# A change to a kernel

A Trainium2 kernel in raw Bass. Each change is traced through the code before it is run; then its result is given, and at the end why.

## The inputs

From the reference program:

~~~python
D_MODEL = 1024
BATCH = 1
SEQ = 1024
DEPTH = 2
DEC_BATCH = 8
DEC_SEQ = 1
PAST_LEN = 1024
PAGE_SIZE = 128
HEAD_DIM = 64
N_ATT_HEADS = 8
N_KV_HEADS = 2
GQA = N_ATT_HEADS // N_KV_HEADS
IDX_HEADS = 4
IDX_DIM = 64
TOPK_MAX = 256
CONV_WIDTH = 3
CONV_CH = 512
RWKV_HEADS = 8
RWKV_DIM = RWKV_HEADS * HEAD_DIM
LORA_W = 64
LORA_A = 64
LORA_G = 128
GN_EPS = 64e-5
CMP_BLOCK = 32
SEL_BLOCK = 64
CMP_PER_SEL = SEL_BLOCK // CMP_BLOCK
N_SEL_BLOCKS = 8
WINDOW = 512
N_BUCKETS = 32
MAX_DISTANCE = 128
N_EXPERTS = 16
N_GROUPS = 4
EXPERTS_PER_GROUP = N_EXPERTS // N_GROUPS
TOP_K = 2
D_EXPERT = 512
ROUTE_BLOCK = 128
Q_BLOCK = 128
N_EVEN = (DEPTH + 1) // 2
N_ODD = DEPTH // 2
RMS_EPS = 1e-6
NEG = -1e30
FORCE = 1e9
A_Q = N_ATT_HEADS * HEAD_DIM
A_KV = 2 * N_KV_HEADS * HEAD_DIM
MIX_WIDTH = A_Q + CONV_CH
EVEN_SPLITS = (A_Q, A_KV, IDX_HEADS * IDX_DIM, IDX_DIM, IDX_HEADS, CONV_CH, CONV_CH, CONV_CH)
C_SPLITS = (RWKV_DIM, RWKV_DIM, RWKV_DIM, LORA_W, LORA_A, LORA_G)
~~~

The reference program's inputs, by name, type and shape:

~~~text
x_prompt: float32 [1, 1024, 1024]
x_sample: float32 [8, 1, 1024]
c_prompt: float32 [1, 1024]
c_sample: float32 [8, 1024]
page_table: int32 [8, 8]
cache_a_kv: float32 [1, 80, 128, 2, 2, 64]
cache_a_kidx: float32 [1, 80, 128, 64]
state_b_conv: float32 [1, 8, 2, 512]
state_c_wkv: float32 [1, 8, 8, 64, 64]
state_c_shift: float32 [1, 8, 1792]
cache_d_cmp: float32 [1, 80, 128, 2, 2, 64]
cache_d_slc: float32 [1, 80, 128, 2, 2, 64]
cache_d_win: float32 [1, 8, 512, 2, 2, 64]
rel_bias: float32 [32, 8]
w_router: float32 [1024, 16]
b_router: float32 [16]
w_ada: float32 [2, 1024, 6144]
b_ada: float32 [2, 6144]
g_norm_mix: float32 [2, 1024]
g_norm_ffn: float32 [2, 1024]
w_expert_gate: float32 [2, 16, 1024, 512]
w_expert_up: float32 [2, 16, 1024, 512]
w_expert_down: float32 [2, 16, 512, 1024]
e_w_in: float32 [1, 1024, 2628]
e_w_out: float32 [1, 1024, 1024]
a_q_norm: float32 [1, 64]
a_k_norm: float32 [1, 64]
b_conv_w: float32 [1, 3, 512]
b_conv_b: float32 [1, 512]
o_w_in: float32 [1, 1024, 3096]
o_w_out: float32 [1, 1024, 1024]
c_mu: float32 [1, 1792]
c_w0: float32 [1, 512]
c_w_up: float32 [1, 64, 512]
c_a0: float32 [1, 512]
c_a_up: float32 [1, 64, 512]
c_g_up: float32 [1, 128, 512]
c_k_k: float32 [1, 512]
c_k_a: float32 [1, 512]
c_r_k: float32 [1, 8, 64]
c_ln_w: float32 [1, 512]
c_ln_b: float32 [1, 512]
d_q_norm: float32 [1, 64]
d_k_norm: float32 [1, 3, 64]
d_cmp_pe: float32 [1, 2, 32, 64]
d_cmp_w: float32 [1, 2, 2048, 64]
~~~

## The kernel

This version passes the check below. Parts that the changes do not touch are left out, as marked.

~~~python
import itertools
from contextlib import ExitStack
import numpy as np
import concourse.bass as bass
from concourse import mybir
F32 = mybir.dt.float32
U32 = mybir.dt.uint32
I32 = mybir.dt.int32
ALU = mybir.AluOpType
ACT = mybir.ActivationFunctionType
AX = mybir.AxisListType
P = 128
D = 1024
SEQ = 1024
DEPTH = 2
NB = 8
TILES = SEQ // P
TOK = SEQ + NB
KC = D // P
# ... lines 20 to 23 left out
PAST = 1024
# ... lines 25 to 29 left out
IDXH = 4
# ... lines 31 to 37 left out
NCMP = SEQ // CMP
# ... lines 39 to 66 left out
def signals(nc, ctx, names):
    return [ctx.enter_context(nc.semaphore(n)) for n in names.split()]
def tile_of(nc, ctx, name, shape, dt=F32):
    return ctx.enter_context(nc.sbuf_tensor(name, shape, dt, allow_name_mangling=True))
def bank_of(nc, ctx, name, shape):
    return ctx.enter_context(nc.psum_tensor(name, shape, F32, allow_name_mangling=True))
def clear_signals(nc, sems, pool_dma=()):
    for s in pool_dma:
        nc.gpsimd.dma_reset(range(s.num, s.num + 1))
    for s in sems:
        nc.gpsimd.sem_clear(s)
    nc.all_engine_barrier()
class InOrder:
    def __init__(self, eng):
        self.eng = eng
        self.count = {}
# ... lines 83 to 96 left out
def stage_constants(nc, G):
    with ExitStack() as c:
        lead = tile_of(nc, c, "lead_rows", [LEAD, P_ODD])
        zeroed, made, stored, started = signals(nc, c, "zeroed ident_made lead_stored x_loaded")
        with nc.Block() as block:
            @block.gpsimd
            def _(pool):
                pool.memset(G["ident"][:, :], 0.0).then_inc(zeroed, 1)
                pool.memset(G["ones"][:, :], 1.0).then_inc(zeroed, 1)
                pool.memset(lead[:, :], 0.0).then_inc(zeroed, 1)
                pool.wait_ge(zeroed, 3)
                pool.affine_select(out=G["ident"][:, :], in_=G["ident"][:, :], compare_op=ALU.not_equal,
                                   fill=1.0, base=0, pattern=[[-1, P]], channel_multiplier=1).then_inc(made, 1)
                pool.wait_ge(made, 1)
            @block.sync
            def _(sp):
# ... lines 113 to 118 left out
                sp.dma_start(G["z_even"][0:LEAD, :], lead[:, 0:P_EVEN])\
                  .then_inc(stored, 16)
                sp.dma_start(G["z_odd"][0:LEAD, :], lead[:, 0:P_ODD])\
                  .then_inc(stored, 16)
                sp.wait_ge(stored, 32)
                sp.wait_ge(started, 48)
        clear_signals(nc, [zeroed, made, stored, started])
ADA_RING = 4
ADA_Q = 32
ADA_COLS = 512
ADA_CHUNKS = DEPTH * 6 * D // ADA_COLS
ADA_GROUP = 4
NROW = 1 + NB
class BiasTables:
    CUTS = [(a, min(a + 512, OH_W)) for a in range(0, OH_W, 512)]
    ROW_CUTS = ((0, 512), (512, 1024), (1024, 1025))
    def __init__(self, nc, c):
# ... lines 136 to 144 left out
        self.near = tile_of(nc, c, "near_made", [P, NH, 2 * P])
# ... lines 146 to 149 left out
        self.sems = signals(nc, c, "tables_loaded table_made line_summed line_copied line_stored wins_loaded zeroed "
# ... lines 151 to 173 left out
    def store_banks(self, sp, G):
        sp.wait_ge(self.cols_copied, len(self.groups))
        sp.dma_start(G["near_d"], self.near[:, :, :]).then_inc(self.banks_stored, 16)
        sp.dma_start(G["cmp_bias_d"], self.cmp[:, :, :]).then_inc(self.banks_stored, 16)
        sp.wait_ge(self.row_copied, 3)
        sp.dma_start(G["row_bias_d"], self.rows[:, :]).then_inc(self.banks_stored, 16)
# ... lines 180 to 228 left out
        for h in range(NH):
            last = pe.matmul(self.win_ps[0][:, h * 64:(h + 1) * 64], self.cwin[:, h, :], self.turn[0:64, 64:P],
                             start=True, stop=True)
        last.then_inc(self.cols_summed, 1)
# ... lines 233 to 240 stand in the diff
        part = [tile_of(nc, c, f"mod_part{i}", [P, ADA_COLS]) for i in range(2)]
        B = BiasTables(nc, c)
        ct_ps = bank_of(nc, c, "cT_ps", [P, KC, NROW])
        part_ps = [bank_of(nc, c, f"mod_part_ps{i}", [P, ADA_COLS]) for i in range(2)]
        sum_ps = [bank_of(nc, c, f"mod_ps{i}", [NROW, ADA_COLS]) for i in range(2)]
        sems = signals(nc, c, "w0 w1 w2 w3 b_loaded0 b_loaded1 mod_stored0 mod_stored1 c_loaded silu_done cT_transposed "
                              "cT_cleared cT_ready fold_made parts_summed part_copied mod_summed mod_ready")
        w_loaded, b_loaded, mod_stored = sems[0:4], sems[4:6], sems[6:8]
        (c_loaded, silu_done, cT_transposed, cT_cleared, cT_ready, fold_made, parts_summed, part_copied, mod_summed,
         mod_ready) = sems[8:]
        def columns(q):
            layer, at = divmod(q * ADA_COLS, 6 * D)
            return layer, slice(at, at + ADA_COLS)
        def group_columns(j):
            layer, at = divmod(j * ADA_GROUP * ADA_COLS, 6 * D)
            return layer, slice(at, at + ADA_GROUP * ADA_COLS)
        with nc.Block() as block:
            @block.sync
            def _(sp):
# ... lines 260 to 266 stand in the diff
                            sp.wait_ge(mod_ready, (j - 1) * ADA_GROUP)
                        layer, cols = group_columns(j)
                        sp.dma_start(bias[j % 2][:, :], G["b_ada"][layer, cols].partition_broadcast(NROW))\
                          .then_inc(b_loaded[j % 2], 16)
                    if q >= ADA_RING:
                        sp.wait_ge(parts_summed, q - ADA_RING + 1)
                    layer, cols = columns(q)
                    sp.dma_start(w[q % ADA_RING][:, :, :], G["w_ada"][layer].rearrange("(k p) n -> p k n", p=P)[:, :, cols])\
                      .then_inc(w_loaded[q % ADA_RING], 16)
                    if q == ADA_RING - 1:
# ... lines 277 to 284 stand in the diff
                B.gpsimd(pool)
            @block.scalar
            def _(act):
                act.wait_ge(c_loaded, 32)
                act.activation(c_sb[:, :], c_sb[:, :], ACT.Silu).then_inc(silu_done, 1)
                def store(j):
# ... lines 291 to 306 stand in the diff
                pe.wait_ge(silu_done, 1)
                for k in range(KC):
                    last = pe.transpose(ct_ps[:, k, :], c_sb[:, k * P:(k + 1) * P], G["ident"][0:NROW, 0:NROW])
                last.then_inc(cT_transposed, 1)
                B.sum_lines(pe)
                pe.wait_ge(cT_ready, 1)
                pe.wait_ge(fold_made, 4)
                def fold_parts(q):
                    pe.wait_ge(part_copied, q + 1)
                    if q >= 2:
# ... lines 317 to 323 stand in the diff
                    for k in range(KC):
                        strip = slice(k % 4 * ADA_Q, (k % 4 + 1) * ADA_Q)
                        last = pe.matmul(part_ps[q % 2][strip, :], cT[:, k, :], w[q % ADA_RING][:, k, :],
                                         start=(k < 4), stop=(k >= 4))
                    last.then_inc(parts_summed, 1)
                    if q:
# ... lines 330 to 336 stand in the diff
                dve.wait_ge(cT_cleared, 1)
                dve.wait_ge(cT_transposed, 1)
                dve.tensor_copy(cT[:, :, 0:NROW], ct_ps[:, :, :]).then_inc(cT_ready, 1)
                dve.tensor_copy(fold[:, :], G["ident"][:, 0:NROW]).then_inc(fold_made, 1)
                for g in range(1, 4):
                    dve.wait_ge(fold_made, g)
                    dve.tensor_tensor(fold[:, :], fold[:, :], G["ident"][:, g * ADA_Q:g * ADA_Q + NROW], ALU.add)\
# ... lines 344 to 350 stand in the diff
                        if j >= 2:
                            dve.wait_ge(mod_stored[j % 2], 16 * (j // 2))
                    dve.wait_ge(mod_summed, q + 1)
                    dve.tensor_tensor(m_sb[j % 2][:, at], sum_ps[q % 2][:, :], bias[j % 2][:, at], ALU.add)\
                       .then_inc(mod_ready, 1)
# ... lines 356 to 361 stand in the diff
    NM = TILES + 1
    with ExitStack() as c:
        gain = tile_of(nc, c, "gain_b", [P, D])
        amp = tile_of(nc, c, "amp_b", [P, 2, D])
        shift = tile_of(nc, c, "shift_b", [P, 2, D])
        h = [tile_of(nc, c, f"h_tile{i}", [P, D]) for i in range(RING)]
        junk = [tile_of(nc, c, f"sq_rows{i}", [P, D]) for i in range(2)]
        ss = tile_of(nc, c, "h_ss", [P, 4, NM])
        hT_ps = [bank_of(nc, c, f"hT_ps{i}", [P, KC, P]) for i in range(RING)]
        names = "gain_loaded shift_loaded ss_filled amp_made squares_summed mean_made rms_made rstd_made h_scaled h_made " \
                "h_transposed copied h_stored0 h_stored1 h_stored2"
        sems = signals(nc, c, names)
        (gain_loaded, shift_loaded, ss_filled, amp_made, squares_summed, mean_made, rms_made, rstd_made, h_scaled, h_made,
         h_transposed, copied), h_stored = sems[0:12], sems[12:]
        def rows_of(t):
            return (P, 0) if t < TILES else (NB, 1)
        def trio(g):
            return slice(g * TRIO, (g + 1) * TRIO)
        with nc.Block() as block:
            @block.sync
            def _(sp):
                sp.dma_start(gain[:, :], gain_dram.partition_broadcast(P)).then_inc(gain_loaded, 16)
                for j, dst, sem in ((first + 1, amp, gain_loaded), (first, shift, shift_loaded)):
                    cols = slice(j * D, (j + 1) * D)
                    sp.dma_start(dst[:, 0, :], G["mod"][0, layer, cols].partition_broadcast(P)).then_inc(sem, 16)
                    sp.dma_start(dst[0:NB, 1, :], G["mod"][1:1 + NB, layer, cols]).then_inc(sem, 16)
# ... lines 388 to 392 left out
                if rows_dram is not None:
                    for t in range(NM):
                        rows, _ = rows_of(t)
                        sp.wait_ge(h_made, t + 1)
                        sp.dma_start(rows_dram[t * P:t * P + rows, :], h[t % RING][0:rows, :]).then_inc(h_stored[t % RING], 16)
                    for i in range(RING):
                        sp.wait_ge(h_stored[i], 16 * (NM // RING))
            @block.gpsimd
            def _(pool):
                pool.memset(ss[:, :, :], 1.0).then_inc(ss_filled, 1)
                if router is not None:
                    router.gpsimd(pool, G)
            @block.scalar
            def _(act):
# ... lines 407 to 417 left out
                def copy_tile(t):
                    rows, _ = rows_of(t)
                    act.wait_ge(h_transposed, t + 1)
                    act.copy(featT[:, :, t * P:t * P + rows], hT_ps[t % RING][:, :, 0:rows]).then_inc(copied, 1)
# ... lines 422 to 437 left out
            def _(dve):
# ... lines 439 to 445 left out
                def one(t):
                    rows, kind = rows_of(t)
                    hs = h[t % RING][0:rows, :]
                    if t >= RING:
                        dve.wait_ge(h_transposed, t - RING + 1)
                        if rows_dram is not None:
                            dve.wait_ge(h_stored[t % RING], 16 * (t // RING))
# ... lines 453 to 479 left out
            def _(pe):
                for t in range(NM):
                    rows, _ = rows_of(t)
                    if t >= RING:
                        pe.wait_ge(copied, t - RING + 1)
# ... lines 485 to 499 left out
        clear_signals(nc, sems + (router.sems if router is not None else []))
class SampleStrips:
    def __init__(self, nc, c):
        self.rows = tile_of(nc, c, "smp_T", [P, KC, ADA_Q])
        self.fold = tile_of(nc, c, "smp_fold", [P, NB])
        self.part = [tile_of(nc, c, f"smp_part{i}", [P, 512]) for i in range(2)]
        self.part_ps = [bank_of(nc, c, f"smp_part_ps{i}", [P, 512]) for i in range(2)]
        self.sum_ps = [bank_of(nc, c, f"smp_ps{i}", [NB, 512]) for i in range(2)]
        self.sems = signals(nc, c, "smp_cleared smp_ready smp_fold_made smp_parts_summed smp_part_copied smp_summed")
        (self.cleared, self.ready, self.fold_made, self.parts_summed, self.part_copied, self.summed) = self.sems
    def gpsimd(self, pool):
        pool.memset(self.rows[:, :, :], 0.0).then_inc(self.cleared, 1)
    def prepare(self, dve, G):
        dve.tensor_copy(self.fold[:, :], G["ident"][:, 0:NB]).then_inc(self.fold_made, 1)
# ... lines 514 to 519 left out
    def sum_parts(self, pe, i, w, n):
        if i == 0:
            pe.wait_ge(self.ready, 1)
        if i >= 2:
            pe.wait_ge(self.part_copied, i - 1)
# ... lines 525 to 528 left out
    def copy_parts(self, act, i, n):
        act.wait_ge(self.parts_summed, i + 1)
        if i >= 2:
            act.wait_ge(self.summed, i - 1)
        act.copy(self.part[i % 2][:, 0:n], self.part_ps[i % 2][:, 0:n]).then_inc(self.part_copied, 1)
    def fold_parts(self, pe, i, n, taken):
        if i == 0:
            pe.wait_ge(self.fold_made, 4)
        pe.wait_ge(self.part_copied, i + 1)
        if i >= 2:
            pe.wait_ge(taken, i - 1)
        pe.matmul(self.sum_ps[i % 2][:, 0:n], self.fold[:, :], self.part[i % 2][:, 0:n], start=True, stop=True)\
          .then_inc(self.summed, 1)
# ... lines 542 to 545 left out
class ProjectWeights:
    def __init__(self, nc, c, w_dram, width):
        self.view = w_dram.rearrange("(k p) n -> p k n", p=P)
        self.chunks = even_chunks(width)
        n = self.chunks[0][1]
        self.w = [tile_of(nc, c, f"w_cols{i}", [P, KC, n]) for i in range(2)]
        self.loaded = signals(nc, c, "w_loaded0 w_loaded1")
    def load(self, sp, i):
        c0, n = self.chunks[i]
        for part in range(2):
# ... lines 556 to 564 left out
def stage_project(nc, G, W, prompt_rows, sample_rows, fill=False):
# ... lines 566 to 604 left out
            def _(pool):
                S.gpsimd(pool)
# ... lines 607 to 662 left out
        sems = signals(nc, c, "w_loaded0 w_loaded1 gate_loaded mix_summed mix_gated x_added s_gated s_added")
# ... lines 664 to 678 left out
            def _(pool):
                S.gpsimd(pool)
# ... lines 681 to 695 left out
            def _(act):
                for half in range(2):
                    S.copy_parts(act, half, 512)
# ... lines 699 to 716 left out
    G["near"] = tile_of(nc, c, "near_bias", [P, NH, 2 * P])
    G["far_mask"] = tile_of(nc, c, "causal_bank", [P, 15 * P])
# ... lines 719 to 727 left out
        loaded, filled, masked = sems = signals(nc, c, "banks_loaded filled masked")
        with nc.Block() as block:
            @block.gpsimd
            def _(pool):
                make_far_mask(pool, G["far_mask"], filled, masked)
            @block.sync
            def _(sp):
                sp.dma_start(G["near"][:, :, :], G["near_d"]).then_inc(loaded, 16)
                if cmp_bias is not None:
                    sp.dma_start(cmp_bias[:, :, :], G["cmp_bias_d"]).then_inc(loaded, 16)
                sp.dma_start(G["row_bias"][:, :], G["row_bias_d"]).then_inc(loaded, 16)
                sp.wait_ge(loaded, 48 if cmp_bias is not None else 32)
# ... lines 740 to 742 left out
class AttendUnits:
    def __init__(self, nc, c):
# ... lines 745 to 753 left out
        self.sems = signals(nc, c, "lg_summed lg_masked mask_kept bias_made exp_done p_transposed pT_copied pv_summed "
                                   "o_scaled o_inverted")
        (self.lg_summed, self.lg_masked, self.mask_kept, self.bias_made, self.exp_done, self.p_transposed, self.pT_copied,
         self.pv_summed, self.o_scaled, self.o_inverted) = self.sems
    def bias(self, pool, step, n, mask, mask_near, near_head, at):
# ... lines 759 to 812 left out
class TopByBits:
    BITS = range(30, -1, -1)
    def __init__(self, nc, c, rows, width, name, rank=None):
        self.sign = tile_of(nc, c, f"{name}_signed", [rows, width])
        self.flag = tile_of(nc, c, f"{name}_flag", [rows, width])
        self.rank = rank if rank is not None else tile_of(nc, c, f"{name}_rank", [rows, width])
        self.count = tile_of(nc, c, f"{name}_count", [rows, 1])
        self.need = tile_of(nc, c, f"{name}_need", [rows, 1])
        self.side = tile_of(nc, c, f"{name}_side", [rows, 1])
        self.drop = tile_of(nc, c, f"{name}_drop", [rows, 1], U32)
        self.guess = [tile_of(nc, c, f"{name}_guess{i}", [rows, 1], U32) for i in range(2)]
# ... lines 824 to 832 left out
        now, then = self.guess[b % 2], self.guess[1 - b % 2]
# ... lines 834 to 838 left out
    def finish(self, dve, step, sem, x, n):
# ... lines 840 to 847 left out
def stage_even_prompt(nc, G):
    ident, featT, near, far_mask, z = G["ident"], G["featT"], G["near"], G["far_mask"], G["z_even"]
    kv_out = G["a_kv_p"][0, 0].rearrange("s two kv d -> s (two kv d)")
    with ExitStack() as c:
# ... lines 852 to 866 left out
        rel = [tile_of(nc, c, f"rel{i}", [P, SEQ]) for i in range(2)]
# ... lines 868 to 875 left out
        loaded, cleared, scaled = setup = signals(nc, c, "weights_loaded buffers_cleared gain_scaled")
        with nc.Block() as block:
            @block.sync
            def _(sp):
                for j in range(3):
                    sp.dma_start(cw[:, j, :], G["b_conv_w"][0, j].partition_broadcast(P)).then_inc(loaded, 16)
                sp.dma_start(cw[:, 3, :], G["b_conv_b"][0].partition_broadcast(P)).then_inc(loaded, 16)
                for kv in range(NKV):
                    sp.dma_start(gq[kv * HD:(kv + 1) * HD, :], G["a_q_norm"][0].unsqueeze(1)).then_inc(loaded, 16)
                sp.dma_start(gk[:, :], G["a_k_norm"][0].partition_broadcast(P)).then_inc(loaded, 16)
            @block.gpsimd
            def _(pool):
                for buf in (qTz[0][:, :, :], qTz[1][:, :, :], att.biased[0][:, :], att.biased[1][:, :], score[0][:, 0:P],
                            score[1][:, 0:P], score[2][:, 0:P]):
                    pool.memset(buf, 0.0).then_inc(cleared, 1)
            @block.vector
            def _(dve):
                dve.wait_ge(loaded, 112)
                dve.tensor_scalar(gq[:, :], gq[:, :], HD ** -0.5, None, ALU.mult).then_inc(scaled, 1)
# ... lines 895 to 1190 left out
class SampleState:
    def __init__(self, nc, c):
        self.Qz = tile_of(nc, c, "Qz", [P, NB, NH])
        self.KnT = tile_of(nc, c, "KnT", [P, 2, NB])
        self.Vn = tile_of(nc, c, "Vn", [1, 2, NB, P])
        self.mask = tile_of(nc, c, "s_mask", [NB * NH, PAST + 1])
        self.scale = tile_of(nc, c, "s_scale", [NB * NH, 3])
        self.o = tile_of(nc, c, "s_o", [P, 2, P])
        self.cat = tile_of(nc, c, "s_cat", [NB, D])
def strip_of(b):
    return slice(b % 4 * 32, b % 4 * 32 + NH), b // 4
def sample_logits(nc, G, st, load_keys, keys, load_more, more, n_tiles, branch, KV, kidx=None):
# ... lines 1203 to 1207 left out
    steps = 4 if kidx else 2
# ... lines 1209 to 1220 left out
        sems = signals(nc, c, "more_loaded0 more_loaded1 staged k_transposed kT_copied "
                              "ki_transposed kiT_copied l_summed l_copied r_summed r_copied l_stored")
# ... lines 1223 to 1229 left out
            def _(sp):
                for b in range(NB):
                    load_keys(sp, b, KV, keys_loaded[b])
                sp.wait_ge(l_stored, stores * NB)
            @block.gpsimd
            def _(pool):
                for b in range(NB):
                    if more and b >= TURN:
                        pool.wait_ge(ki_transposed if kidx else k_transposed, b - 1)
                    load_more(pool, b, KV, Ki[b % TURN] if kidx else None, more_loaded[b % TURN])
# ... lines 1240 to 1319 left out
def sample_attend(nc, G, st, n_tiles, branch, KV, first_key, gate, accumulate):
# ... lines 1321 to 1324 left out
    with ExitStack() as c:
# ... lines 1326 to 1332 left out
        sems = signals(nc, c, "l_loaded masked max_made exp_done scaled transposed pT_copied o_summed")
# ... lines 1334 to 1336 left out
            def _(sp):
                sp.dma_start(S[:, :], G["s_logits"][:, 0:W]).then_inc(l_loaded, 16)
# ... lines 1339 to 1360 left out
            def _(act):
                act.wait_ge(max_made, 1)
                act.activation(S[:, :], S[:, :], ACT.Exp, bias=mx[:, 0:1], accum_out=mx[:, 1:2]).then_inc(exp_done, 1)
# ... lines 1364 to 1380 left out
        clear_signals(nc, sems)
def sample_concat(nc, G, st, layer_kind="even"):
    ident, featT = G["ident"], G["featT"]
    with ExitStack() as c:
        t_ps = bank_of(nc, c, "s_cat_ps", [P, KC, NB])
        sems = signals(nc, c, "o_stored cat_loaded cat_transposed")
# ... lines 1387 to 1391 left out
            def _(pe):
                pe.wait_ge(cat_loaded, 48 if odd else 32)
                for k in range(KC):
                    last = pe.transpose(t_ps[:, k, :], st.cat[:, k * P:(k + 1) * P], ident[0:NB, 0:NB])
                last.then_inc(cat_transposed, 1)
            @block.vector
            def _(dve):
                dve.wait_ge(cat_transposed, 1)
                dve.tensor_copy(featT[:, :, SEQ:TOK], t_ps[:, :, :])
# ... lines 1401 to 1413 left out
        clear_signals(nc, sems)
# ... lines 1415 to 1419 left out
def stage_even_sample(nc, G):
# ... lines 1421 to 1426 left out
    with ExitStack() as c:
# ... lines 1428 to 1432 left out
        with ExitStack() as c2:
# ... lines 1434 to 1444 left out
            sems = signals(nc, c2, "z_loaded w_loaded cleared expand_cut1 expand_made normed mean_made rms_made kn_ready "
                                   "transposed conv_step u_made conv_made stored")
            (z_loaded, w_loaded, cleared, expand_cut1, expand_made, normed, mean_made, rms_made, kn_ready, transposed,
             conv_step, u_made, conv_made, stored) = sems
            with nc.Block() as block:
                @block.sync
                def _(sp):
# ... lines 1452 to 1461 left out
                    sp.dma_start(kv_out[:, KVW:A_KV], zs[:, E_V:E_QI]).then_inc(stored, 16)
                    sp.dma_start(G["a_kidx_s"][0, :, 0, :], zs[:, E_KI:E_WI]).then_inc(stored, 16)
                    sp.dma_start(G["b_conv_s"][0, :, 0, :], buf[:, 1, :]).then_inc(stored, 16)
                    sp.wait_ge(kn_ready, 1)
                    sp.dma_start(kv_out[:, 0:KVW], qn[:, 4, :, :].rearrange("p a d -> p (a d)")).then_inc(stored, 16)
                    sp.wait_ge(u_made, 1)
                    sp.dma_start(G["b_conv_s"][0, :, 1, :], tmp[:, 0, :]).then_inc(stored, 16)
                    sp.wait_ge(stored, 80)
# ... lines 1470 to 1492 left out
                def _(act):
                    act.wait_ge(mean_made, 1)
                    act.activation(rms[:, 1, :], rms[:, 0, :], ACT.Sqrt).then_inc(rms_made, 1)
                @block.tensor
                def _(pe):
                    pe.wait_ge(kn_ready, 1)
                    for g in range(5):
                        pe.transpose(t_ps[:, g, :], qn[:, g, :, :].rearrange("p a d -> p (a d)"), ident[0:NB, 0:NB])
                    for g in range(5):
                        last = pe.transpose(i_ps[:, g, :], zs[:, E_QI + g * HD:E_QI + (g + 1) * HD], ident[0:NB, 0:NB])
                    last.then_inc(transposed, 1)
                @block.vector
                def _(dve):
# ... lines 1506 to 1517 left out
                    for kv in range(NKV):
                        cols = slice(kv * GQA * HD, (kv + 1) * GQA * HD)
# ... lines 1520 to 1531 left out
                    for kv in range(NKV):
                        half = slice(kv * HD, (kv + 1) * HD)
# ... lines 1534 to 1536 left out
                    dve.tensor_copy(QiT[:, :, :], i_ps[:, 0:IDXH, :].rearrange("p i b -> p b i"))
                    dve.tensor_copy(KiN[:, :], i_ps[:, IDXH, :])
            clear_signals(nc, sems)
        KV = tile_of(nc, c, "s_KV", [P, NB * PAGES, A_KV])
        def load_keys(sp, b, KV, sem):
            page_loads(sp, G, b, range(PAGES), kv_cache, lambda j: KV[:, b * PAGES + j, :], sem)
        def load_index(pool, b, KV, Ki, sem):
# ... lines 1544 to 1560 stand in the diff
                    dve.wait_ge(rel_loaded, 16)
                    step(dve.tensor_scalar(score[:, :], rel[:, 0, :], wi[:, 0:1], None, ALU.mult), scored)
                    for i in range(1, IDXH):
                        step(dve.scalar_tensor_tensor(score[:, :], rel[:, i, :], wi[:, i:i + 1], score[:, :],
                                                      ALU.mult, ALU.add), scored)
                    top.begin(dve, step, picked, score[:, :], PAST + 1)
                    for b in top.BITS:
                        top.round(dve, step, picked, b, PAST + 1)
                    top.finish(dve, step, picked, score[:, :], PAST + 1)
                    step(dve.tensor_scalar(score[:, :], top.flag[:, :], -NEG, NEG, ALU.mult, ALU.add), mask_made)
                    dve.wait_ge(spread, 1)
                    for i, (a, e) in enumerate(spans):
# ... lines 1573 to 1583 stand in the diff
ALWAYS = -(-2 * TOK // P)
NT = TILES + 1
EPG = NEXP // NGRP
RINGS = 3
PLAN_RING, PLAN_NEED, PLAN_RUN, PLAN_LAST, PLAN_STORED = range(5)
PLAN_ROWS = 5
class Routing:
    def __init__(self, nc, c):
        self.idx = tile_of(nc, c, "moe_idx", [P, NT, 2], I32)
        self.plan = tile_of(nc, c, "moe_plan", [1, PLAN_ROWS, BLOCKS], I32)
        self.wts = tile_of(nc, c, "moe_wts", [P, NT, 2])
        self.s = tile_of(nc, c, "moe_s", [P, NT, NEXP])
def stack_identities(pool, step, G, sem, fold, n):
    step(pool.tensor_copy(fold, G["ident"][:, 0:n]), sem)
    for g in range(1, 4):
        step(pool.tensor_tensor(fold, fold, G["ident"][:, g * 32:g * 32 + n], ALU.add), sem)
class Router:
    def __init__(self, nc, c, M):
        self.s = M.s
        self.w = tile_of(nc, c, "w_router_sb", [P, KC, 32])
        self.part = tile_of(nc, c, "r_part_sum", [P, P])
        self.fold = tile_of(nc, c, "r_fold", [P, NEXP])
        self.part_ps = bank_of(nc, c, "r_part_ps", [P, 512])
        self.l_ps = bank_of(nc, c, "r_l_ps", [P, NT, NEXP])
        self.sems = signals(nc, c, "router_loaded router_cleared r_fold_made r_parts_summed r_part_copied r_summed s_made")
        (self.loaded, self.cleared, self.fold_made, self.parts_summed, self.part_copied, self.summed, self.made) = self.sems
# ... lines 1610 to 1616 left out
    def sum_parts(self, pe, featT, t, rows):
        if t == 0:
            pe.wait_ge(self.loaded, 16)
        if t:
            pe.wait_ge(self.part_copied, t)
# ... lines 1622 to 1625 left out
    def copy_parts(self, act, t, rows):
        act.wait_ge(self.parts_summed, t + 1)
        if t:
            act.wait_ge(self.summed, t)
        act.copy(self.part[:, 0:rows], self.part_ps[:, 0:rows]).then_inc(self.part_copied, 1)
    def fold_parts(self, pe, t, rows):
        if t == 0:
            pe.wait_ge(self.fold_made, 4)
        pe.wait_ge(self.part_copied, t + 1)
        pe.matmul(self.l_ps[0:rows, t, :], self.part[:, 0:rows], self.fold[:, :], start=True, stop=True)\
          .then_inc(self.summed, 1)
    def scores(self, act):
        act.wait_ge(self.cleared, 2)
        act.wait_ge(self.summed, NT)
        act.activation(self.s[:, 0:TILES, :], self.l_ps[:, 0:TILES, :], ACT.Sigmoid).then_inc(self.made, 1)
        act.activation(self.s[0:NB, TILES, :], self.l_ps[0:NB, TILES, :], ACT.Sigmoid).then_inc(self.made, 1)
class ExpertWeights:
    def __init__(self, nc, c, G, layer):
# ... lines 1644 to 1653 left out
        self.sems = signals(nc, c, "wg_loaded wu_loaded wd_loaded x_gathered")
        self.loaded, self.gathered = self.sems[0:3], self.sems[3]
# ... lines 1656 to 1663 left out
def stage_route(nc, G, M, X):
    ones = G["ones"]
    PAIRS, GROUP = 2 * NT, 3
    with ExitStack() as c:
# ... lines 1668 to 1676 left out
        fold = tile_of(nc, c, "r_fold", [P, 32])
# ... lines 1678 to 1695 left out
        part = tile_of(nc, c, "r_part", [P, 2, NT])
# ... lines 1697 to 1708 left out
        sems = signals(nc, c, names)
        (b_loaded, filled, cut, chain, took_made, pos_summed, rows_hit, parts_hit, slots_summed, slots_made,
         folded, strips_summed, strip_copied) = sems
        with nc.Block() as block:
            @block.sync
            def _(sp):
                sp.dma_start(br[:, :], G["b_router"].partition_broadcast(P)).then_inc(b_loaded, 16)
                for e in range(RINGS):
                    for m in range(3):
                        X.load(sp, m, e)
# ... lines 1719 to 1736 left out
            def _(pe):
# ... lines 1738 to 1755 left out
                pe.matmul(slot_ps[:, :], strip[:, :], fold[:, :], start=True, stop=True).then_inc(slots_summed, 1)
# ... lines 1757 to 1853 left out
def stage_experts(nc, G, M, X):
# ... lines 1855 to 1857 left out
    with ExitStack() as c:
# ... lines 1859 to 1868 left out
        sems = signals(nc, c, "sid_ready x_transposed xT_dve xT_act g_summed u_summed silu_done hid_made hid_transposed "
                              "hT_copied y_summed y_dve y_act y_stored pool_passed act_passed")
# ... lines 1871 to 1886 left out
        with nc.Block() as block:
            @block.sync
            def _(sp):
                summed = (g_summed, u_summed, y_summed)
# ... lines 1891 to 1997 left out
def stage_combine(nc, G, layer, M, gate_row, last):
    x = G["x"]
    RING = 4
    with ExitStack() as c:
        gate = tile_of(nc, c, "m_gate", [P, 2, D])
        y = [[tile_of(nc, c, f"m_y{s}{j}", [P, D]) for j in range(2)] for s in range(RING)]
        sems = signals(nc, c, "gate_loaded y_weighted y_summed y_gated x_added y_got0 y_got1 y_got2 y_got3 x_stored")
        (loaded, weighted, summed, gated, x_added), gathered, x_stored = sems[0:5], sems[5:9], sems[9]
        def rows_of(t):
            return (P, 0) if t < TILES else (NB, 1)
# ... lines 2008 to 2030 left out
            def _(act):
                for t in range(NT):
                    rows, _ = rows_of(t)
                    first = y[t % RING][0][0:rows, :]
                    act.wait_ge(gathered[t % RING], 32 * (t // RING + 1))
                    act.activation(first, first, ACT.Copy, scale=M.wts[0:rows, t, 0:1]).then_inc(weighted, 1)
# ... lines 2037 to 2051 left out
def moe_sublayer(nc, G, layer):
    with ExitStack() as c:
        M = Routing(nc, c)
# ... lines 2055 to 2064 left out
class RwkvWeights:
    def __init__(self, nc, c):
        self.mu = tile_of(nc, c, "c_mu_b", [P, P_C])
        self.w0 = tile_of(nc, c, "c_w0_b", [P, RW])
        self.a0 = tile_of(nc, c, "c_a0_b", [P, RW])
        self.kk = tile_of(nc, c, "c_kk_b", [P, RW])
        self.ka = tile_of(nc, c, "c_ka_b", [P, RW])
        self.up = tile_of(nc, c, "c_up", [P, RW])
        self.g_up = tile_of(nc, c, "c_gup", [P, RW])
# ... lines 2074 to 2080 left out
class RwkvInputs:
    def __init__(self, nc, c, bank_a, bank_b, bank_c, bank_t):
# ... lines 2083 to 2090 left out
        self.sems = signals(nc, c, "rw_z_loaded rw_mixed rw_low_made rw_low_T rw_lowT_copied rw_up_summed rw_sig_w "
                                   "rw_sig_a rw_a_shifted rw_w_shifted rw_sq_made rw_norm_made rw_chain rw_g_copied")
# ... lines 2093 to 2100 left out
            def _(sp):
                if load is not None:
                    load(sp, z, prev, z_loaded)
            @block.gpsimd
            def _(pool):
                pool.wait_ge(mixed, 1)
                pool.tensor_copy(q[R, RQ_R, :], z[R, O_R:O_K])
                pool.tensor_copy(q[R, RQ_V, :], z[R, O_V:O_WD])
# ... lines 2109 to 2162 left out
def stage_rwkv_prompt(nc, G):
    ident, featT, z_dram = G["ident"], G["featT"], G["z_odd"]
    NC = P // CH
    NPAIR = NH // 2
# ... lines 2167 to 2169 left out
    with ExitStack() as c:
# ... lines 2171 to 2183 left out
        after = tile_of(nc, c, "m_after", [P, P])
# ... lines 2185 to 2206 left out
        A = [tile_of(nc, c, f"rw_A{i}", [P, 2, NPAIR, P]) for i in range(2)]
        AT = [tile_of(nc, c, f"rw_AT{i}", [P, 2, NPAIR, P]) for i in range(2)]
        spare = featT[:, 4:8, :].rearrange("p k n -> p (k n)")[:, 0:4 * 2 * NPAIR * P]\
# ... lines 2210 to 2222 left out
        loaded, filled, cut, made = setup = signals(nc, c, "rw_loaded rw_filled rw_cut rw_masks")
        with nc.Block() as block:
            @block.sync
            def _(sp):
                W.load(sp, G, loaded)
                sp.dma_start(rk[:, :], G["c_r_k"][0].rearrange("h d -> (h d)").partition_broadcast(P)).then_inc(loaded, 16)
                sp.dma_start(lnw[:, :], G["c_ln_w"][0].partition_broadcast(P)).then_inc(loaded, 16)
                sp.dma_start(lnb[:, :], G["c_ln_b"][0].partition_broadcast(P)).then_inc(loaded, 16)
                sp.wait_ge(loaded, 16 * 11)
# ... lines 2232 to 2252 left out
            def _(dve):
                dve.wait_ge(cut, 11)
                dve.tensor_scalar(nup[:, :], excl[:, :], -1.0, None, ALU.mult)
                dve.tensor_scalar(nlow[:, :], after[:, :], -1.0, None, ALU.mult)
# ... lines 2257 to 2728 left out
def stage_rwkv_sample(nc, G):
    z = G["z_odd"]
    R = NB * NH
    with ExitStack() as c:
        W = RwkvWeights(nc, c)
        banks = [bank_of(nc, c, f"rs_ps{i}", [P, 512]) for i in range(4)]
        I = RwkvInputs(nc, c, banks[0], banks[1], banks[2], banks[3][:, :].rearrange("p (h s) -> p h s", h=4))
        (loaded,) = setup = signals(nc, c, "rs_loaded")
        with nc.Block() as block:
            @block.sync
            def _(sp):
                W.load(sp, G, loaded)
                sp.wait_ge(loaded, 16 * 8)
# ... lines 2742 to 2753 left out
        sems = signals(nc, c, "q_stored q_spread s_loaded decay_made chain sq_made rms_made state_made row_made stored")
        q_stored, q_spread, s_loaded, decay_made, chain, sq_made, rms_made, state_made, row_made, stored = sems
# ... lines 2756 to 2776 left out
            def _(act):
                act.wait_ge(q_spread, 16 * NB)
                act.activation(v7[:, RQ_SW, :], v7[:, RQ_SW, :], ACT.Exp, scale=-DECAY).then_inc(decay_made, 1)
                act.wait_ge(sq_made, 1)
                act.activation(st[:, 2:3], st[:, 1:2], ACT.Sqrt).then_inc(rms_made, 1)
# ... lines 2782 to 2818 left out
class Compressed:
    def __init__(self, nc, c):
        self.KT = tile_of(nc, c, "cmp_KT", [P, 1 + NB, NCMP])
        self.V = tile_of(nc, c, "cmp_V", [NCMP, 1 + NB, P])
        self.V4 = tile_of(nc, c, "cmp_V4", [P, P])
# ... lines 2824 to 2845 left out
        sems = signals(nc, c, "cmp_loaded cmp_rows0 cmp_rows1 cmp_pe_T cmp_pe_ready cmp_filled cmp_bank0 "
                              "cmp_bank1 cmp_bank2 cmp_bank3 cmp_copied_dve cmp_copied_act cmp_summed cmp_pos_ready "
                              "cmp_kc_made cmp_vT_made cmp_sq_made cmp_ss_summed cmp_ms_made cmp_rms_made cmp_rstd_made "
                              "cmp_v_T cmp_v_copied cmp_w_cleared cmp_w_loaded")
        more_loaded = signals(nc, c, "cmp_more0 cmp_more1")
        loaded, rows_loaded, (peT, pe_ready, filled) = sems[0], sems[1:3], sems[3:6]
# ... lines 2852 to 2982 left out
def stage_nsa_prompt(nc, G, C):
    ident, featT, near, far_mask, z = G["ident"], G["featT"], G["near"], G["far_mask"], G["z_odd"]
# ... lines 2985 to 2993 left out
    with ExitStack() as c:
# ... lines 2995 to 3022 left out
        loaded, cleared, cut, forced, scaled = setup = signals(nc, c, "w_loaded cleared cut forced scaled")
        with nc.Block() as block:
            @block.sync
            def _(sp):
                for kv in range(NKV):
                    sp.dma_start(gq[kv * HD:(kv + 1) * HD, :], G["d_q_norm"][0].unsqueeze(1)).then_inc(loaded, 16)
                for i in range(2):
                    sp.dma_start(gk[:, i, :], G["d_k_norm"][0, 1 + i].partition_broadcast(P)).then_inc(loaded, 16)
            @block.gpsimd
            def _(pool):
# ... lines 3033 to 3048 left out
                for kv in range(NKV):
                    for g in range(GQA):
                        part = slice(g * NCMP, (g + 1) * NCMP)
# ... lines 3052 to 3077 left out
        def cols(t):
            return slice(t * P, (t + 1) * P)
# ... lines 3080 to 3347 left out
def stage_nsa_sample(nc, G, C):
# ... lines 3349 to 3357 left out
    with ExitStack() as c:
        st = SampleState(nc, c)
        QzAll = st.Qz
        with ExitStack() as c2:
# ... lines 3362 to 3390 left out
            with nc.Block() as block:
                @block.sync
                def _(sp):
# ... lines 3394 to 3422 left out
                    sp.wait_ge(stored, 96)
# ... lines 3424 to 3435 left out
                def _(act):
                    act.copy(cbias_rows[:, :], row_bias[:, CMP - 1:PAST:CMP]).then_inc(bias_copied, 1)
# ... lines 3438 to 3554 left out
        (cleared,) = sems = signals(nc, c, "mask_cleared")
        with nc.Block() as block:
            @block.vector
            def _(dve):
                step = InOrder(dve)
                step(dve.memset(st.mask[:, PAST - WINDOW:PAST + 1], 0.0), cleared)
                step(dve.memset(st.mask[:, PAST - WINDOW:PAST - WINDOW + 1], NEG), cleared)
        clear_signals(nc, sems)
# ... lines 3563 to 3565 left out
        sample_attend(nc, G, st, NW, 1, KV, PAST - WINDOW, 2, True)
        sample_concat(nc, G, st, "odd")
def build_program(nc, dram):
    G = dict(dram)
    def scratch(name, shape, dt=F32):
        G[name] = nc.dram_tensor(name, shape, dt).ap()
    scratch("mod", [1 + NB, DEPTH, 6 * D])
    scratch("z_even", [LEAD + TOK, P_EVEN])
    scratch("z_odd", [LEAD + TOK, P_ODD])
    scratch("s_logits", [NB * NH, PAST + 1])
    scratch("s_rel", [NB, IDXH, PAST + 1])
# ... lines 3577 to 3584 left out
    scratch("row_bias_d", [NB * NH, PAST + 1])
# ... lines 3586 to 3588 left out
    with ExitStack() as c:
        G["ident"] = tile_of(nc, c, "ident", [P, P])
        G["ones"] = tile_of(nc, c, "ones", [P, P])
        G["pages"] = tile_of(nc, c, "pages", [1, NB * PAGES], I32)
# ... lines 3593 to 3598 stand in the diff
                W = ProjectWeights(nc, c3, G["e_w_in"][0], P_EVEN)
                stage_modulate(nc, G, 0, G["g_norm_mix"][0], 0, following=W)
                stage_project(nc, G, W, G["z_even"][LEAD:Z_S], G["z_even"][Z_S:Z_S + NB], True)
            with ExitStack() as c3:
# ... lines 3603 to 3608 left out
        with ExitStack() as c2:
            G["featT"] = tile_of(nc, c2, "featT", [P, KC, TOK])
# ... lines 3611 to 3652 left out
~~~

## The check

Each version is built for the chip and then run in the instruction-level simulator with its race detector on. The run must end, and the outputs must be finite and agree with the reference within bounds. A version can fail by a data race, a semaphore race, a deadlock, NaN or inf, wrong values, a read of memory that it has not written, or a refusal by the build. The simulator fills memory that was never written with NaN and refuses most reads of bytes that still belong to an earlier tile.

## Change 1, to the kernel above

~~~diff
--- before.py
+++ after.py
@@ -233,8 +233,7 @@
 def stage_ada(nc, G):
     with ExitStack() as c:
         c_sb = tile_of(nc, c, "c_rows", [NROW, D])
-        cT = tile_of(nc, c, "cT", [P, KC, ADA_Q])
-        fold = tile_of(nc, c, "fold", [P, NROW])
+        cT, fold = G["ada_cT"], G["ada_fold"]
         w = [tile_of(nc, c, f"w_ada{i}", [P, KC, ADA_COLS]) for i in range(ADA_RING)]
         bias = [tile_of(nc, c, f"b_ada_rows{i}", [NROW, ADA_GROUP * ADA_COLS]) for i in range(2)]
         m_sb = [tile_of(nc, c, f"mod_rows{i}", [NROW, ADA_GROUP * ADA_COLS]) for i in range(2)]
@@ -260,7 +259,7 @@
                 sp.dma_start(c_sb[0:1, :], G["c_prompt"]).then_inc(c_loaded, 16)
                 sp.dma_start(c_sb[1:NROW, :], G["c_sample"]).then_inc(c_loaded, 16)
                 B.load_tables(sp, G)
-                for q in range(ADA_CHUNKS):
+                for q in range(ADA_CHUNKS // DEPTH):
                     j = q // ADA_GROUP
                     if q % ADA_GROUP == 0:
                         if j >= 2:
@@ -277,8 +276,7 @@
                         B.store_line(sp, G)
                     if q == ADA_RING:
                         B.load_windows(sp, G)
-                    if q == 3 * ADA_RING:
-                        B.store_banks(sp, G)
+                B.store_banks(sp, G)
             @block.gpsimd
             def _(pool):
                 pool.memset(cT[:, :, :], 0.0).then_inc(cT_cleared, 1)
@@ -291,16 +289,16 @@
                     act.wait_ge(mod_ready, (j + 1) * ADA_GROUP)
                     layer, cols = group_columns(j)
                     act.dma_start(G["mod"][:, layer, cols], m_sb[j % 2][:, :]).then_inc(mod_stored[j % 2], 16)
-                for q in range(ADA_CHUNKS):
+                for q in range(ADA_CHUNKS // DEPTH):
                     if q >= 2:
                         act.wait_ge(mod_summed, q - 1)
                     act.wait_ge(parts_summed, q + 1)
                     act.copy(part[q % 2][:, :], part_ps[q % 2][:, :]).then_inc(part_copied, 1)
                     if q % ADA_GROUP == 2 and q > ADA_GROUP:
                         store(q // ADA_GROUP - 1)
-                store(ADA_CHUNKS // ADA_GROUP - 1)
-                act.wait_ge(mod_stored[0], 16 * (ADA_CHUNKS // ADA_GROUP // 2))
-                act.wait_ge(mod_stored[1], 16 * (ADA_CHUNKS // ADA_GROUP // 2))
+                store(ADA_CHUNKS // DEPTH // ADA_GROUP - 1)
+                act.wait_ge(mod_stored[0], 16 * ((ADA_CHUNKS // DEPTH // ADA_GROUP + 1) // 2))
+                act.wait_ge(mod_stored[1], 16 * (ADA_CHUNKS // DEPTH // ADA_GROUP // 2))
                 act.wait_ge(B.banks_stored, 48)
             @block.tensor
             def _(pe):
@@ -317,7 +315,7 @@
                         pe.wait_ge(mod_ready, q - 1)
                     pe.matmul(sum_ps[q % 2][:, :], fold[:, :], part[q % 2][:, :], start=True, stop=True)\
                       .then_inc(mod_summed, 1)
-                for q in range(ADA_CHUNKS):
+                for q in range(ADA_CHUNKS // DEPTH):
                     pe.wait_ge(w_loaded[q % ADA_RING], 16 * (q // ADA_RING + 1))
                     if q >= 2:
                         pe.wait_ge(part_copied, q - 1)
@@ -330,7 +328,7 @@
                         fold_parts(q - 1)
                     if q == 2 * ADA_RING:
                         B.turn_columns(pe)
-                fold_parts(ADA_CHUNKS - 1)
+                fold_parts(ADA_CHUNKS // DEPTH - 1)
             @block.vector
             def _(dve):
                 B.make_table(dve)
@@ -344,7 +342,7 @@
                        .then_inc(fold_made, 1)
                 B.copy_lines(dve)
                 B.copy_rows(dve)
-                for q in range(ADA_CHUNKS):
+                for q in range(ADA_CHUNKS // DEPTH):
                     j, at = q // ADA_GROUP, slice(q % ADA_GROUP * ADA_COLS, (q % ADA_GROUP + 1) * ADA_COLS)
                     if q % ADA_GROUP == 0:
                         dve.wait_ge(b_loaded[j % 2], 16 * (j // 2 + 1))
@@ -356,6 +354,82 @@
                     if q == 2 * ADA_RING - 1:
                         B.copy_columns(dve)
         clear_signals(nc, sems + B.sems)
+class AdaBehind:
+    N = ADA_CHUNKS // DEPTH
+    HALF = KC // 2
+    RING = 3
+    def __init__(self, nc, c, G, spare, spare_free, spare_count):
+        def rows_of(tile):
+            return tile.rearrange("p (k n) -> p k n", k=self.HALF)
+        size = self.HALF * ADA_COLS
+        self.w = [rows_of(G["near"].rearrange("p h x -> p (h x)")), rows_of(spare[:, 0:size]),
+                  rows_of(spare[:, size:2 * size])]
+        self.spare_free, self.spare_count = spare_free, spare_count
+        bank = G["far_mask"]
+        self.part = [bank[:, 0:ADA_COLS], bank[:, ADA_COLS:2 * ADA_COLS]]
+        self.m = bank[0:NROW, 2 * ADA_COLS:3 * ADA_COLS]
+        self.bias = tile_of(nc, c, "late_bias", [1, ADA_COLS])
+        self.part_ps = [bank_of(nc, c, f"late_part_ps{i}", [P, ADA_COLS]) for i in range(2)]
+        self.sum_ps = [bank_of(nc, c, f"late_ps{i}", [NROW, ADA_COLS]) for i in range(2)]
+        self.loaded = signals(nc, c, "late_loaded0 late_loaded1 late_loaded2")
+        self.steps = signals(nc, c, "late_bias_loaded late_stored late_half_summed late_part_copied late_summed late_made")
+        self.b_loaded, self.stored, self.half_summed, self.part_copied, self.summed, self.made = self.steps
+        self.sems = self.loaded + self.steps
+    def cols(self, q):
+        return slice(q * ADA_COLS, (q + 1) * ADA_COLS)
+    def sync(self, sp, G):
+        w = G["w_ada"][DEPTH - 1].rearrange("(k p) n -> p k n", p=P)
+        for q in range(self.N):
+            for h in range(2):
+                n = 2 * q + h
+                if n == 1:
+                    sp.wait_ge(self.spare_free, self.spare_count)
+                if n >= self.RING:
+                    sp.wait_ge(self.half_summed, n - self.RING + 1)
+                sp.dma_start(self.w[n % self.RING], w[:, h * self.HALF:(h + 1) * self.HALF, self.cols(q)])\
+                  .then_inc(self.loaded[n % self.RING], 16)
+            if q:
+                sp.wait_ge(self.summed, q)
+            sp.dma_start(self.bias[:, :], G["b_ada"][DEPTH - 1:DEPTH, self.cols(q)]).then_inc(self.b_loaded, 16)
+        sp.wait_ge(self.stored, 16 * self.N)
+    def tensor(self, pe, G):
+        def fold_parts(q):
+            pe.wait_ge(self.part_copied, q + 1)
+            if q >= 2:
+                pe.wait_ge(self.made, q - 1)
+            pe.wait_ge(self.b_loaded, 16 * (q + 1))
+            pe.matmul(self.sum_ps[q % 2][:, :], G["ada_fold"][:, :], self.part[q % 2], start=True, stop=False)
+            pe.matmul(self.sum_ps[q % 2][:, :], G["ones"][0:1, 0:NROW], self.bias[:, :], start=False, stop=True)\
+              .then_inc(self.summed, 1)
+        for q in range(self.N):
+            if q >= 2:
+                pe.wait_ge(self.part_copied, q - 1)
+            for h in range(2):
+                n = 2 * q + h
+                pe.wait_ge(self.loaded[n % self.RING], 16 * (n // self.RING + 1))
+                for k in range(self.HALF):
+                    last = pe.matmul(self.part_ps[q % 2][k * ADA_Q:(k + 1) * ADA_Q, :], G["ada_cT"][:, h * self.HALF + k, :],
+                                     self.w[n % self.RING][:, k, :], start=(h == 0), stop=(h == 1))
+                last.then_inc(self.half_summed, 1)
+                if q and h == 0:
+                    fold_parts(q - 1)
+        fold_parts(self.N - 1)
+    def scalar(self, act, G):
+        def finish(q):
+            if q:
+                act.wait_ge(self.stored, 16 * q)
+            act.wait_ge(self.summed, q + 1)
+            act.copy(self.m, self.sum_ps[q % 2][:, :]).then_inc(self.made, 1)
+            act.wait_ge(self.made, q + 1)
+            act.dma_start(G["mod"][:, DEPTH - 1, self.cols(q)], self.m).then_inc(self.stored, 16)
+        for q in range(self.N):
+            act.wait_ge(self.half_summed, 2 * q + 2)
+            if q >= 2:
+                act.wait_ge(self.summed, q - 1)
+            act.copy(self.part[q % 2], self.part_ps[q % 2][:, :]).then_inc(self.part_copied, 1)
+            if q:
+                finish(q - 1)
+        finish(self.N - 1)
 def stage_modulate(nc, G, layer, gain_dram, first, rows_dram=None, following=None, router=None):
     x, featT = G["x"], G["featT"]
     RING, TRIO = 3, 3
@@ -1544,17 +1618,23 @@
             page_loads(pool, G, b, range(PAGES), ki_cache, lambda j: Ki[:, j, :], sem)
         sample_logits(nc, G, st, load_keys, PAGES, load_index, PAGES, PAGES, 0, KV, (QiT, KiN))
         with ExitStack() as c2:
-            rel = tile_of(nc, c2, "s_rel_rows", [NB, IDXH, PAST + 1])
+            rel_room = tile_of(nc, c2, "s_rel_rows", [P, IDXH * (PAST + 1)])
+            rel = rel_room[0:NB, :].rearrange("p (i n) -> p i n", i=IDXH)
             score = tile_of(nc, c2, "s_score", [NB, PAST + 1])
             top = TopByBits(nc, c2, NB, PAST + 1, "s_top")
             m_ps = bank_of(nc, c2, "s_m_ps", [R, 3, 512])
             sems = signals(nc, c2, "rel_loaded scored picked mask_made spread")
             rel_loaded, scored, picked, mask_made, spread = sems
+            A = AdaBehind(nc, c2, G, rel_room, scored, IDXH)
             spans = ((0, 512), (512, 1024), (1024, 1025))
             with nc.Block() as block:
                 @block.sync
                 def _(sp):
                     sp.dma_start(rel[:, :, :], G["s_rel"]).then_inc(rel_loaded, 16)
+                    A.sync(sp, G)
+                @block.scalar
+                def _(act):
+                    A.scalar(act, G)
                 @block.vector
                 def _(dve):
                     step = InOrder(dve)
@@ -1573,11 +1653,12 @@
                         dve.tensor_copy(st.mask[:, a:e], m_ps[:, i, 0:e - a])
                 @block.tensor
                 def _(pe):
+                    A.tensor(pe, G)
                     pe.wait_ge(mask_made, 1)
                     for i, (a, e) in enumerate(spans):
                         last = pe.matmul(m_ps[:, i, 0:e - a], expand[:, :], score[:, a:e], start=True, stop=True)
                     last.then_inc(spread, 1)
-            clear_signals(nc, sems)
+            clear_signals(nc, sems + A.sems)
         sample_attend(nc, G, st, PAGES, 0, KV, 0, 0, False)
         sample_concat(nc, G, st)
 BLOCKS = (2 * TOK + NEXP * (P - 1)) // P
@@ -3593,6 +3674,8 @@
         G["x"] = tile_of(nc, c, "x", [P, TILES + 1, D])
         with ExitStack() as c2:
             stage_constants(nc, G)
+            G["ada_cT"] = tile_of(nc, c2, "ada_cT", [P, KC, ADA_Q])
+            G["ada_fold"] = tile_of(nc, c2, "ada_fold", [P, NROW])
             stage_ada(nc, G)
             G["featT"] = tile_of(nc, c2, "featT", [P, KC, TOK])
             with ExitStack() as c3:
~~~

### Trace

1. Hunks in order.
- `stage_ada` takes `cT, fold` from `G["ada_cT"]`, `G["ada_fold"]`.
- The loops of its four engines run to `ADA_CHUNKS // DEPTH`. `B.store_banks` moves behind the sync loop. The scalar tail has new `mod_stored` counts.
- `AdaBehind` is new: weight slots in `near` and in the spare room, `part` and `m` in `far_mask`, a `late_bias` tile, four PSUM banks, nine semaphores.
- `rel_room` is `[P, 4100]` instead of `[NB, 4, 1025]`. The selection block gains sync, scalar and tensor work and clears `A.sems`.
- `build_program` allocates `ada_cT` and `ada_fold` in `c2`.

2. Shortened loops. `ADA_CHUNKS` = 2·6·1024/512 = 24, so 12 trips and groups j = 0, 1, 2, all in layer 0. The vector engine fills `bias[j % 2]` consumers for q = 0..11. Sync at q = 8 (j = 2) waits `mod_ready` ≥ 4, the end of group 0. At q = 11 it waits `parts_summed` ≥ 8. Both are met without any later sync work.

3. Do the stores add up? The scalar loop calls `store(0)` at q = 6 and `store(1)` at q = 10; the tail calls `store(2)`. Slot 0 gets stores 0 and 2, so 32; the wait is 16·((3+1)//2) = 32. Slot 1 gets 16; the wait is 16·(3//2) = 16. For j = 2 the vector engine waits `mod_stored[0]` ≥ 16, which is store 0. The counts are exact.

4. Does a bias-table call fall outside the shorter loops? `B.store_line` and `load_windows` fire by q = 4, `copy_columns` at q = 7, `turn_columns` at q = 8. The old `store_banks` at q = 12 would never fire, and it now stands behind the loop. Could vector stall at q = 7 in `copy_columns` while PE at q = 8 needs it? PE calls `fold_parts(7)` before `turn_columns`, and vector has finished q = 7 on that fold alone. So PE reaches the column work. Scalar's `banks_stored` ≥ 48 is met by the three DMAs of `store_banks`.

5. Who writes cT and fold before the late use? In `stage_ada`, `pool.memset(cT...)`, `tensor_copy(cT[:, :, 0:NROW], ...)`, the `tensor_copy` into `fold` and the three adds into `fold` write them. They now live in `c2`, which also holds `featT` and the even layer, and no printed line rewrites them. All 32 columns of each chunk are written, so every strip of `part_ps` gets 32 finite rows.

6. Shapes. `near` is 8·256 = 2048 floats; `size` = 4·512 = 2048, viewed `[P, 4, 512]`. The spare slices are 0:2048 and 2048:4096 of 4100. `far_mask` has 1920 columns; `part` takes 0:1024 and `m` takes 1024:1536 on 9 partitions. Weight source `w[:, 4h:4h+4, cols]` is `[128, 4, 512]`; cols end at 12·512 = 6144 = 6·D. Stationary chunk `h * HALF + k` matches the loaded rows.

7. Are `near` and `far_mask` alive and unneeded here? They are allocated in the same helper; another one loads `near` and `row_bias` together and fills `far_mask`. The calls at 3603-3608 and their scopes are left out. Printed readers of `near` and `far_mask` are the prompt stages, and the next layer's banks come again from `near_d`. No printed line shows a conflict.

8. Spare room against `rel`. `rel` occupies partitions 0..7 of the bytes used by slots 1 and 2. Sync's first write there is n = 1, after `wait_ge(scored, 4)`. The reads of `rel` are one `tensor_scalar` and three `scalar_tensor_tensor`, each stepped on `scored`: exactly 4. The later `top` calls use `picked`. The rel DMA precedes those reads through `rel_loaded`. Slot 0 is `near`, so n = 0 needs no such wait.

9. Weight ring, three slots. n = 3 waits `half_summed` ≥ 1, the last reader of slot 0. n = 12 (q = 6) waits ≥ 10, so half 9 is done. n = 23 waits ≥ 21, so half 20 is done. PE waits `loaded[n % 3]` ≥ 16·(n//3+1); at n = 23 that is 128 on slot 2, which has eight loads. A slot's next DMA follows PE's use of the previous one, so only one DMA is in flight per semaphore of the ring, as the Trainium skill's DMA page advises.

10. Can the new bias wait close a cycle? Sync at q issues halves 2q and 2q+1, then waits `summed` ≥ q. That needs `fold_parts(q-1)`, reached after half 2q. It also needs bias q-1, issued in the preceding trip, and `part_copied` ≥ q, which needs `half_summed` ≥ 2q. Half 2q+1 waits `half_summed` ≥ 2q-1 only. For q = 1: load 2; load 3 waits 1; PE sums half 2, folds 0; `summed` = 1; bias 1 loads. At q = 11 it is the same, and the final fold finds bias 11 issued and `b_loaded` reaching 192. No cycle.

11. Scalar order. At q = 5 scalar waits `half_summed` ≥ 12 and `summed` ≥ 4, copies into `part[1]`, last read by fold 3, then runs `finish(4)`: `stored` ≥ 64, `summed` ≥ 5. Fold 4 runs on PE after half 10, before half 11, so it precedes the 12. Fold 4 itself needs `made` ≥ 3, which is `finish(2)` from trip 3. At the end `finish(11)` makes `stored` 192, the value sync waits for.

12. PSUM reuse. PE at q = 7 waits `part_copied` ≥ 6, so copy 5 has left `part_ps[1]`. Fold 7 waits `made` ≥ 6, so `finish(5)` has read `sum_ps[1]`. Scalar reads a bank only after its `half_summed` or `summed` increment, attached to the last matmul; the Trainium skill's tensor-engine page says matmuls complete in program order. No two engines meet in a bank.

13. Accumulation flags. Halves h = 0 use `start=True` on four different 32-row strips, h = 1 adds. The Trainium skill's PSUM page makes the clear region bank × quadrant, so the four groups do not clear each other. The fold between them goes to another bank. In the fold the first matmul starts `sum_ps`, and the second adds `ones[0:1, 0:9]` transposed times the `[1, 512]` bias: each of 9 rows gets the bias once. Contraction is 1 on both operands, starting at partition 0.

14. The `m` path. `finish` waits all earlier stores, copies, waits its own `made`, and then issues the DMA, so the DMA reads landed bytes. It writes `G["mod"][:, 1, cols]`. Layer 1 rows are first read by the layer 1 modulate, behind sync's 192 wait and the barrier in `clear_signals`. Stage 0 uses layer 0 only.

15. PSUM count: `m_ps` 3 banks, plus 4, gives 7 of 8. Banks in the unprinted outer lines cannot be seen.

16. SBUF in the selection scope, bytes per partition from printed shapes: x 36864, ident and ones 1024, featT 33024, near 8192, far_mask 7680, row_bias 4100, `SampleState` 17744, KV 65536, rel_room 16400, score 4100, three `top` tiles 12300, late_bias 2048, ada tiles 1060. The sum is 210072. Pages adds 256 and small unseen tiles a few hundred, against about 208 KiB. It fits on the printed shapes, with about 2.5 KiB left. `rel_room` adds nothing, since fewer partitions reserve the same bytes. Other stages of the even layer grow by 1060 bytes; their totals cannot be formed.

17. Tail. `clear_signals(nc, sems + A.sems)` covers all nine semaphores. PE's `mask_made` wait after `A.tensor` delays only the spread matmuls; nothing in `A` waits on the mask.

18. Weighing. No ordering, count or value fault was found. The remaining risk is space: step 16 leaves little room, and unseen tiles could cross the limit. The riskiest access is the weight load into rel's room, closed by `sp.wait_ge(self.spare_free, self.spare_count)` with four `scored` steps. The forecast is that it passes.

Verdict before the run: it passes the check (chance of passing: 80 in 100).

### Result

The version passed the check.

## Why change 1 passed

A near version failed with a semaphore race:

~~~text
SemaphoreRace: Pool (I-545) clears semaphore 123:mod_stored0 from 32 to 0 but is not ordered after these increments of it, which may then land after it:
  Activation (I-232) (incremented it to 32)
~~~

From that version to this one:

~~~diff
--- before.py
+++ after.py
@@ -298,5 +298,5 @@
                         store(q // ADA_GROUP - 1)
                 store(ADA_CHUNKS // DEPTH // ADA_GROUP - 1)
-                act.wait_ge(mod_stored[0], 16 * (ADA_CHUNKS // DEPTH // ADA_GROUP // 2))
+                act.wait_ge(mod_stored[0], 16 * ((ADA_CHUNKS // DEPTH // ADA_GROUP + 1) // 2))
                 act.wait_ge(mod_stored[1], 16 * (ADA_CHUNKS // DEPTH // ADA_GROUP // 2))
                 act.wait_ge(B.banks_stored, 48)
~~~

The easiest break was the tail of `stage_ada`. With 24 chunks there were 6 groups, three stores per slot, and both waits asked for 48. The change leaves 12 chunks and 3 groups: `store(0)` and `store(2)` use slot 0, `store(1)` uses slot 1. The totals are now 32 and 16.

The line that keeps this right is `act.wait_ge(mod_stored[0], 16 * ((ADA_CHUNKS // DEPTH // ADA_GROUP + 1) // 2))`, which is 16 · (4 // 2) = 32. The near version floors 3 // 2 and waits for 16, which `store(0)` alone reaches. Nothing then orders the increments of `store(2)` before the clear. The message names exactly this: Pool (I-545) clears `mod_stored0` "from 32 to 0", unordered after Activation (I-232), "incremented it to 32". The last store of slot 0 is the one that reaches 32. The wait on `mod_stored[1]` stays 16 · (3 // 2) = 16 and is exact. The wait on `B.banks_stored` covers another semaphore.

The rule that an increment must be ordered before a clear comes from the message. The Trainium skill's DMA page adds that only the full count means all data has landed, so 16 does not cover the second store. What a late increment would do on a chip is not run.

The trace in hindsight. The forecast was right. Step 3 decided it: slot 0 "gets stores 0 and 2, so 32", against a wait of 32, the very count on which the near version fails. Step 2 is false where it says "The vector engine fills `bias[j % 2]` consumers": sync fills `bias` by DMA and the vector engine reads it in the add. Its counts, 4 and 8, are right. The byte sum of step 16 recounts to 210072, and the pass settles that space suffices. Steps 4, 7, 14, 15 and 16 lean partly on left-out lines: the bodies of the bias-table helpers, the scopes of `near` and `far_mask`, the later readers of `mod`, outer PSUM banks and unseen tiles. The pass closes those doubts as far as the check goes.

To carry over. When a loop that alternates between two slots is shortened so that its group count becomes odd, recount each slot's stores against its final wait before the semaphores are cleared, rounding up for slot 0.
